# A change to a kernel

A Trainium2 kernel in Tile. Each change is traced through the code before it is run; then its result is given, and at the end why.

## The inputs

From the reference program:

~~~python
D_MODEL = 2048
BATCH = 1
SEQ = 128
DEPTH = 1
DEC_BATCH = 1
DEC_SEQ = 256
PAST_LEN = 128
GRID_W = 64
GLA_HEADS = 4
GLA_DK = 128
GLA_DV = 256
GLA_KEY_WIDTH = GLA_HEADS * GLA_DK
GLA_VAL_WIDTH = GLA_HEADS * GLA_DV
GLA_RANK = 16
GLA_TAU = 16.0
FOURIER_GROUPS = 4
FOURIER_GROUP_DIM = 256
FOURIER_WIDTH = FOURIER_GROUPS * FOURIER_GROUP_DIM
IN_COLS = 2 * GLA_KEY_WIDTH + 2 * GLA_VAL_WIDTH + 2 * GLA_RANK + FOURIER_WIDTH
FFN_HIDDEN = ((8 * D_MODEL + 3 * 256 - 1) // (3 * 256)) * 256
N_MOD = 6
EPS = 1e-6
kernel_name = "hybrid_gla_fnet_diffusion_step"
_drawn_inputs = setup_inputs
def setup_inputs(seed: int = 0) -> dict:
    key = jax.random.key(seed)
    ks = jax.random.split(key, 32)
    f32 = jnp.float32
    nrm = lambda i, shape, s: (jax.random.normal(ks[i], shape, f32) * s)
    gain = lambda i, shape: 1.0 + 0.05 * jax.random.normal(ks[i], shape, f32)
    st_shape = (DEC_BATCH, DEPTH, GLA_HEADS, GLA_DK, GLA_DV)
    return {
        'x_prompt': nrm(0, (BATCH, SEQ, D_MODEL), 1.0),
        'x_sample': nrm(1, (DEC_BATCH, DEC_SEQ, D_MODEL), 1.0),
        'state_gla_fwd': nrm(2, st_shape, 1.0),
        'state_gla_bwd': nrm(3, st_shape, 1.0),
        'c': nrm(4, (DEC_BATCH, D_MODEL), 1.0),
        'c_ctx': nrm(5, (D_MODEL,), 1.0),
        'w_ada': nrm(6, (DEPTH, D_MODEL, N_MOD * D_MODEL), D_MODEL ** -0.5),
        'b_ada': nrm(7, (DEPTH, N_MOD * D_MODEL), 0.02),
        'norm_pre_mix': gain(8, (DEPTH, D_MODEL)),
        'norm_post_mix': gain(9, (DEPTH, D_MODEL)),
        'norm_pre_ffn': gain(10, (DEPTH, D_MODEL)),
        'norm_post_ffn': gain(11, (DEPTH, D_MODEL)),
        'w_in': nrm(12, (DEPTH, D_MODEL, IN_COLS), D_MODEL ** -0.5),
        'w_a2_fwd': nrm(13, (DEPTH, GLA_RANK, GLA_KEY_WIDTH), GLA_RANK ** -0.5),
        'b_a_fwd': nrm(14, (DEPTH, GLA_KEY_WIDTH), 0.1),
        'w_a2_bwd': nrm(15, (DEPTH, GLA_RANK, GLA_KEY_WIDTH), GLA_RANK ** -0.5),
        'b_a_bwd': nrm(16, (DEPTH, GLA_KEY_WIDTH), 0.1),
        'gla_out_norm': gain(17, (DEPTH, GLA_HEADS, GLA_DV)),
        'w_br_gla': nrm(18, (DEPTH, GLA_VAL_WIDTH, D_MODEL), GLA_VAL_WIDTH ** -0.5),
        'w_br_four': nrm(19, (DEPTH, FOURIER_WIDTH, D_MODEL), FOURIER_WIDTH ** -0.5),
        'w_gate': nrm(20, (DEPTH, D_MODEL, 2 * D_MODEL), D_MODEL ** -0.5),
        'b_gate': nrm(21, (DEPTH, 2 * D_MODEL), 0.02),
        'w_out': nrm(22, (DEPTH, D_MODEL, D_MODEL), D_MODEL ** -0.5),
        'w_ffn_gate': nrm(23, (DEPTH, D_MODEL, FFN_HIDDEN), D_MODEL ** -0.5),
        'w_ffn_up': nrm(24, (DEPTH, D_MODEL, FFN_HIDDEN), D_MODEL ** -0.5),
        'w_ffn_down': nrm(25, (DEPTH, FFN_HIDDEN, D_MODEL), FFN_HIDDEN ** -0.5),
    }
def setup_inputs(seed=0):
    import zlib
    import numpy as np
    out = dict(_drawn_inputs(seed))
    spreads = {}
    factors = {'state_gla_fwd': 6.813, 'state_gla_bwd': 6.951, 'gla_out_norm': 3.031, 'b_gate': 8.0}
    for name, (base, spread) in spreads.items():
        noise = np.random.default_rng([zlib.crc32(name.encode()), seed]).standard_normal(out[name].shape)
        drawn = base * np.exp(spread * noise) if base else spread * noise
        out[name] = __import__('jax').numpy.asarray(drawn.astype(out[name].dtype))
    for name, factor in factors.items():
        out[name] = (out[name] * factor).astype(out[name].dtype)
    return out
~~~

## The kernel

This version passes the check below. Parts that the changes do not touch are left out, as marked.

~~~python
import math
from contextlib import ExitStack
import numpy as np
import concourse.bass as bass
import concourse.tile as tile
from concourse import mybir
from concourse._compat import with_exitstack
from concourse.masks import make_identity
F32 = mybir.dt.float32
F32R = mybir.dt.float32r
U32 = mybir.dt.uint32
AF = mybir.ActivationFunctionType
ALU = mybir.AluOpType
PSUM = bass.MemoryType.PSUM
DRAM = bass.MemoryType.DRAM
ENG = mybir.EngineType
P = 128
D = 2048
KT = D // P
TC = 128
TL = 256
T = TC + TL
CH = 64
NH = 4
DK = 128
DV = 256
TAU = 16.0
EPS = 1e-6
FF = 5632
FT = FF // P
FC = 4
# ... lines 32 to 38 stand in the diff
C_SELS = 640
C_SELR = C_SELS + 2
C_COEF = C_SELR + 64
C_SEL3 = C_COEF + 2
HC, HL = TC // 2 + 1, TL // 2 + 1
HT = HC + HL
C_CE = C_SEL3 + 96
C_CS = C_CE + 4 * 129
C_OD = C_CS + 2 * P
C_CT = C_OD + 4 * 129
NC = C_CT + 2 * (HT + HL)
def _constants():
# ... lines 51 to 53 left out
    same = (j // CH) == (i // CH)
# ... lines 55 to 74 left out
    for g in range(4):
        at = C_CE + 129 * g
        c[:, at : at + P] = np.roll(ce[:, :P], 32 * g, axis=1)
        c[:, at + P] = ce[:, P]
# ... lines 79 to 82 left out
    places = [[(0, n) for n in range(HC)] + [(1, n) for n in range(HL)]]
    places.append([(0, n) for n in range(1, HC - 1)] + [(1, n) for n in range(1, HL - 1)])
    for m, wave in enumerate((np.cos, np.sin)):
        for r_, (seg, n) in enumerate(places[m]):
            N, first = ((TC, 0), (TL, HC))[seg]
# ... lines 88 to 90 left out
            at = C_CT + m * (HT + HL) + (first if r_ < P else HT)
            c[r_ % P, at : at + N // 2 + 1] = v
    return c
@with_exitstack
def tile_step(ctx: ExitStack, tc: tile.TileContext, a, o):
    nc = tc.nc
    PE, ACT, DVE, POOL, SP = nc.tensor, nc.scalar, nc.vector, nc.gpsimd, nc.sync
    ctx.enter_context(nc.allow_non_contiguous_dma(reason="small column loads"))
    const = ctx.enter_context(tc.tile_pool(name="const", bufs=1))
    actp = ctx.enter_context(tc.tile_pool(name="actp", bufs=1))
    wp = ctx.enter_context(tc.tile_pool(name="wp", bufs=4))
    dram = ctx.enter_context(tc.tile_pool(name="dram", bufs=1, space=DRAM))
# ... lines 103 to 105 left out
    POOL.memset(spad, 0.0)
    eps_t = const.tile([P, 1], F32, name="eps_t")
    ones = const.tile([P, P], F32, name="ones")
    POOL.memset(eps_t, EPS)
    POOL.memset(ones, 1.0)
# ... lines 111 to 122 left out
    ctx.enter_context(tc.manual_schedule(engines={ENG.PE, ENG.Activation, ENG.DVE, ENG.Pool}))
    segs = ((0, TC, 0), (TC, T, 1))
    def alloc_A():
        return tuple(actp.tile([P, KT, T], F32R, tag=f"A_{n}", name=f"A_{n}") for n in ("hi", "lo"))
    def alloc_r(t, name):
        return tuple(actp.tile([P, 8, T], F32R, tag=f"{t}_{n}", name=f"{name}_{n}") for n in ("hi", "lo"))
    def halves(t):
        tl = [actp.tile([P, 8, T], F32, tag=f"{t}_{n}", name=f"{t}{n}") for n in ("hi", "lo")]
        return lambda k: tl[k // 8][:, k % 8, :], tl
# ... lines 132 to 157 stand in the diff
        if b == "o":
            srcs += two(a["w_in"], 8 + i)
        elif b == "b":
            folded.add(len(srcs))
            srcs.append(a["w_br_four"][i])
        else:
            srcs.append(a["w_br_gla"][i])
    for i in range(KT):
        srcs += two(a["w_out"], i)
    HEAD = 3
# ... lines 168 to 170 left out
    first = [two(a["w_" + kind], j) for kind, _, j in ffn_order[:HEAD]]
    srcs += [f[g] for g in range(2) for f in first]
    for kind, _, j in ffn_order[HEAD:]:
        srcs += two(a["w_" + kind], j)
    srcs = iter(enumerate(srcs))
    raws, ready = [], []
    spare_raws, depth = [], [0]
    def load(raw=None):
        n, src = next(srcs, (0, None))
        if src is not None:
            spare = spare_raws.pop() if raw is None and spare_raws else None
            if spare:
                raw = spare.tile([P, G], F32, tag="raw3", name="raw3", bufs=3)
            elif raw is None:
                raw = wp.tile([P, G], F32, tag="raw", name="raw", bufs=2)
            dst = raw if len(src.shape) == 2 else raw.rearrange("p (n x) -> p n x", n=src.shape[1])
            SP.dma_start(dst, src)
            raws.append((raw, 1 if n in folded else 2 if n in across else 0, spare))
    fold_in = []
    def fold(raw):
        ws = fold_in[0].tile([P, 2, 4, P], F32, tag="ws", name="ws")
        w = raw.rearrange("p (g i c) -> p i g c", g=4, i=2)
        DVE.tensor_add(ws[:, 0], w[:, 0], w[:, 1])
        DVE.tensor_sub(ws[:, 1], w[:, 1], w[:, 0])
        return ws.rearrange("p i g c -> p (i g c)")
# ... lines 196 to 198 left out
    wq = const.tile([P, KT, 4], F32, name="wq")
    def fold_across(raw):
        x, y = raw.rearrange("p (g i x) -> i p g x", g=2, i=2)
        DVE.tensor_sub(y, x, y)
        DVE.scalar_tensor_tensor(x, x, 2.0, y, op0=ALU.mult, op1=ALU.subtract)
        n, h = divmod(next(crossed), 2)
        ACT.copy(
            wq[:, 2 * n : 2 * n + 2, 2 * h : 2 * h + 2],
            raw.rearrange("p (g i k c) -> p i c k g", g=2, i=2, k=2)[:, 1, 0],
        )
    def split(at=None, eng=DVE, hold=False, defer=None):
        if raws:
            raw, pairs, spare = raws.pop(0)
            if spare and depth[0] > 2:
                spare_raws.append(spare)
            if pairs == 2:
                fold_across(raw)
            while low_due:
                low_due.pop()()
            hi, lo = (
                p.tile([P, G], F32R, tag=t, name=n, bufs=b)
                for n, (p, t, b) in zip(("whi", "wlo"), at or ((wp, "whi", 4), (wp, "wlo", 4)))
# ... lines 221 to 223 left out
            def rest():
                ACT.copy(hi, raw)
                sub = lambda: eng.tensor_sub(lo, raw, hi.bitcast(F32))
                sub() if defer is None else defer.append(sub)
                ready.append((hi, lo))
            if pairs == 2:
                ACT.copy(hi, raw)
                low_due.append(lambda: (DVE.tensor_sub(lo, raw, hi.bitcast(F32)), ready.append((hi, lo))))
            elif pairs and hold:
                half_done.append(rest)
# ... lines 234 to 238 left out
    def push(at=None, eng=DVE, hold=False):
        if not depth[0]:
            load()
        while len(raws) < depth[0]:
            load()
        split(at, eng, hold)
    def take():
        return ready.pop(0)
    def grab(hold=False):
        w = take()
        push(hold=hold)
# ... lines 250 to 253 left out
    def gemm(dst, w, x, kts, n=P, n0=0, k0=0, first=True, last=True):
# ... lines 255 to 260 left out
    def products(w, todo, by_tile=False):
        order = [(x, y) for x in ((0, 1),) for y in todo] if by_tile else [((0,), y) for y in todo] + [((1,), y) for y in todo]
        for ws, (dst, stat, mov, first, last) in order:
# ... lines 264 to 272 left out
    def proj(pool, x, dst, side=None):
        p = pool.tile([P, T], F32, tag="mm", name="pmm")
        for g in range(2):
            gemm(p, grab(), x, 8, k0=8 * g, first=g == 0, last=g == 1)
            if g:
                dst(p)
            step(side)
    def paced(gen, rate):
        due = 0.0
# ... lines 282 to 288 left out
    def split_act(hi, lo, src):
        ACT.copy(hi, src)
        DVE.tensor_sub(lo, src, hi.bitcast(F32))
# ... lines 292 to 299 left out
        for _ in range(n):
            PE.matmul(dst, ones, spad.rearrange("p a b -> p (a b)")[:, 0:T], start=True, stop=True)
    def rsqrt(dst, src, scale):
        ACT.activation(dst, src, AF.Sqrt, bias=eps_t[:, 0:1], scale=scale)
        DVE.reciprocal(dst, dst)
    def rows(pool, dst, r, bufs=2):
# ... lines 306 to 308 left out
        PE.matmul(dst, ones, dg, start=True, stop=True)
    hT = alloc_A()
    psm = ctx.enter_context(tc.tile_pool(name="psm", bufs=3, space=PSUM))
    pss = ctx.enter_context(tc.tile_pool(name="pss", bufs=5, space=PSUM))
    with ExitStack() as s:
        pa = s.enter_context(tc.tile_pool(name="pa", bufs=1))
        pb = s.enter_context(tc.tile_pool(name="pb", bufs=2))
# ... lines 316 to 355 left out
        scr = actp.tile([P, 8, T], F32, tag="B_lo", name="scr")
        pv = [psm.tile([P, 512], F32, tag="mm", name="pv") for _ in range(3)]
        pv += [pss.tile([P, 512], F32, tag="side", name="pv") for _ in range(3)]
        pgm = pss.tile([P, 512], F32, tag="side", name="pgm")
        pgv, pmod = pgm[:, 0:256], pgm[:, 256:512]
        px = pss.tile([P, T], F32, tag="side", name="px")
        def gemv(kb, ks=range(KT)):
# ... lines 363 to 371 left out
        def vprod(kb, w, parts, ts=range(3)):
# ... lines 373 to 378 left out
            for j, t, g in order:
                x_, w_ = js[j]
# ... lines 381 to 386 left out
        def flush(acc, first, dst=None, bank=px):
# ... lines 388 to 391 left out
        def xprod(u, kb, w, bank=px):
            def mm():
                for j, (x_, w_) in enumerate(passes(w)):
                    PE.matmul(bank, w_[:, u * P : (u + 1) * P], hT[x_][:, kb, :], start=j == 0, stop=j == 2)
            return mm, lambda dst=None: flush(xacc[u], kb == 0, dst, bank)
        def lrprod(kb):
            def mm():
# ... lines 399 to 402 left out
            return mm, lambda dst=None: flush(lracc, kb == 0, dst)
# ... lines 404 to 430 left out
        for kb in range(KT):
# ... lines 432 to 439 left out
            todo = []
            if kb > 4 and kb % 4 == 2:
                todo.append(lrprod(kb - 6))
            both = kb > 2
# ... lines 444 to 474 left out
            pm = pb.tile([P, 2, 2], F32, tag="pm", name="pm", bufs=2)
# ... lines 476 to 494 left out
            if kb:
                split_act(hT[0][:, kb, :], hT[1][:, kb, :], hf)
            else:
                ACT.copy(rstd, px)
                DVE.tensor_sub(hT[1][:, kb, :], hf, hT[0][:, kb, :].bitcast(F32))
# ... lines 500 to 504 left out
            if both:
                for mm, _ in xs:
                    mm()
                for _, fl in reversed(xs):
# ... lines 509 to 516 left out
        qk = actp.tile([P, 8, T], F32, tag="C_hi", name="qk")
        lrmm, lrflush = lrprod(KT - 4)
        lrmm()
        lrflush(qk[:, 7, :])
        push()
        vr = [actp.tile([P, 3, 1024], F32R, tag=t, name="vr") for t in ("B_hi", "B_lo")]
        for t in range(3):
            vprod(KT - 1, prev[0], range(3), (t,))
            if t < XU:
                mm, fl = xprod(t, KT - 1, prev[1])
                mm()
                fl(qk[:, t, :])
            for g in range(2):
                cs = slice(512 * g, 512 * g + 512)
                split_act(vr[0][:, t, cs], vr[1][:, t, cs], pv[2 * t + g])
            if t:
                push()
    adap = ctx.enter_context(tc.tile_pool(name="adap", bufs=1))
    def ada_tail(pr, m, half):
        ev = adap.tile([P, 256], F32, tag="adev", name="adev")
        ACT.copy(ev, pr)
        yield
        pt = pss.tile([P, 2, P], F32, tag="side", name="ptm")
        for b in range(2):
            PE.transpose(pt[:, b, :], ev[:, b * P : (b + 1) * P], ident)
        src = pt.rearrange("p b (j r) -> p j b r", r=32)
        mh = mods[:, m, 8 * half : 8 * half + 8, :]
        for c in range(2):
            DVE.tensor_copy(mh[:, :, c].rearrange("p (j b) -> p j b", b=2), src[:, :, :, c])
        bc = lambda v: v[:, 8 * half : 8 * half + 8].unsqueeze(2).to_broadcast([P, 8, 2])
        DVE.tensor_add(mh, mh, bc(bsc1[:, 1, :] if m == 4 else cols[:, m, :]))
        w1 = {2: 1, 4: 2, 5: 3}.get(m)
        if w1 is not None:
            DVE.tensor_mul(mh, mh, bc(norms[:, w1, :]))
    def ada_rest(todo):
        for m, half in todo:
            acc = adap.tile([P, 2, 1024], F32, tag="adacc", name="adacc")
            for k in range(KT):
                w = adap.tile([P, 1024], F32, tag="adaw", name="adaw", bufs=2)
                SP.dma_start(w, a["w_ada"][m - 2, half, k])
                for c in range(2):
                    if k == 0:
                        DVE.tensor_scalar_mul(acc[:, c, :], w, spad[:, k, c : c + 1])
                    else:
                        DVE.scalar_tensor_tensor(
                            acc[:, c, :], w, spad[:, k, c : c + 1], acc[:, c, :], op0=ALU.mult, op1=ALU.add,
                        )
                yield
            yield
            pr = pss.tile([P, 256], F32, tag="side", name="pr")
            for c in range(2):
                for j in range(4):
                    PE.matmul(
                        pr[32 * j : 32 * j + 32, :], selr[:, 32 * c : 32 * c + 32],
                        acc[:, c, j * 256 : (j + 1) * 256], start=c == 0, stop=c == 1,
# ... lines 572 to 592 stand in the diff
        DVE.tensor_add(t, *(x[:, k : k + 2, :].bitcast(F32) for x in hT))
        ACT.copy(r[:, :, 0 : HC + 1 : HC], t[:, :, 0 : TC + 1 : TC])
        for lo, n, e in ((0, TC, 0), (TC, TL, HC)):
            h, o = n // 2, HT + (0 if lo == 0 else HC - 2)
# ... lines 597 to 610 stand in the diff
        cg = actp.tile([P, 8 * T], F32R, tag="C_lo", name="cg")
        tri, a2, lr = cg[:, 0:512], cg[0:98, 768:1792], cg[0:98, 7 * T : 8 * T]
        part = pg.tile([P, 512], F32R, name="a2part")
        raw3 = [pg.tile([P, 768], F32, tag=t, name="raw3") for t in ("la", "lah", "lal")]
        SP.dma_start(raw3[0][:, 0:640], a["consts"][:, 0:640])
# ... lines 616 to 621 left out
        mask = pg.tile([P, 2, CH], U32, name="mask")
        ss = pg.tile([P, 3, 4], F32, name="ss")
# ... lines 624 to 627 left out
        def gla():
            def split2(tags, src):
                out = [pg.tile([P, src.shape[1], src.shape[2]], F32R, tag=t, name="part") for t in tags]
                split_act(*out, src)
                return out
            def mm3(dst, w, x, first, last):
                for j, (wi, xi) in enumerate(((0, 0), (0, 1), (1, 0))):
                    PE.matmul(dst, w[wi], x[xi], start=first and j == 0, stop=last and j == 2)
            for h in range(NH):
                vh = [[v[:, t, h * DV : (h + 1) * DV] for v in vr] for t in range(3)]
                kr = pss.tile([P, 3, P], F32, tag="side", name="kr")
                for t in range(3):
                    PE.transpose(kr[:, t, :], kT[:, h, t * P : (t + 1) * P], ident)
                krs = pg.tile([P, 3, P], F32, tag="krs", name="krs")
                ACT.copy(krs, kr)
                att = pg.tile([P, 3, P], F32, tag="att", name="att")
                POOL.memset(att, 0.0)
                s0 = []
                for d in range(2):
                    s0.append(pg.tile([P, 1, DV], F32, tag=f"s0{d}", name="s0"))
                    SP.dma_start(s0[d], a["s0"][d, h])
                yield
                qin, kin, kcr, kout, dec = [], [], [], [], []
                z = [pss.tile([P, n, 2, P], F32, tag="side", name="z") for n in (2, 1)]
# ... lines 652 to 656 left out
                yield
                la = pg.tile([P, 3, 2, P], F32, tag="la", name="la")
                lap = [la[:, 0:2], la[:, 2:3]]
                for n in range(2):
                    ACT.activation(lap[n], z[n], AF.Abs)
                ACT.activation(la, la, AF.Exp, scale=-1.0)
                ACT.activation(la, la, AF.Ln, bias=1.0)
                for n in range(2):
                    DVE.scalar_tensor_tensor(lap[n], z[n], 0.0, lap[n], op0=ALU.min, op1=ALU.subtract)
                lah, lal = (pg.tile([P, 3, 2, P], F32R, tag=t, name=t) for t in ("lah", "lal"))
                split_act(lah, lal, la)
                yield
                if h == 0:
                    yield
                    yield
                for d in range(2):
                    bT = pss.tile([P, T], F32, tag="side", name="bT")
                    for t in range(3):
                        for j, l in enumerate((lah, lal)):
# ... lines 676 to 679 left out
                    sx = pss.tile([P, 2, P], F32, tag="side", name="sx")
                    for j, l in enumerate((lah, lal)):
# ... lines 682 to 684 left out
                    eb = pg.tile([P, T], F32, tag=f"eb{d}", name="eb")
                    ACT.activation(eb, bT, AF.Exp)
                    ki = pg.tile([P, T], F32, tag=f"ki{d}", name="ki")
# ... lines 688 to 694 left out
                    last = 0 if d else CH - 1
# ... lines 696 to 709 left out
                for d in range(2):
                    ats.append(pss.tile([P, 3, CH], F32, tag="side", name="at"))
# ... lines 712 to 714 left out
                cr = pss.tile([P, 3, CH], F32, tag="side", name="cr")
# ... lines 716 to 726 left out
                yield
                am = pg.tile([P, 3, CH], F32, tag="am", name="am")
                POOL.memset(am, 0.0)
# ... lines 730 to 733 left out
                yield
                for d in range(2):
                    ACT.copy(att[hf(d), :, (1 - d) * CH : (2 - d) * CH], cr[hf(d)])
# ... lines 737 to 739 left out
                yield
                kp = [split2((f"koh{d}", f"kol{d}"), kout[d]) for d in range(2)]
                apt = pg.tile([P, 2, 3, P], F32R, tag="la", name="ap")
                ap = [apt[:, 0], apt[:, 1]]
                split_act(*ap, att)
                yield
                qpt = [pg.tile([P, 2, 3, P], F32R, tag=t, name="qp") for t in ("lah", "lal")]
                qp = [[q[:, d] for q in qpt] for d in range(2)]
                for d in range(2):
                    split_act(*qp[d], qin[d].rearrange("p (t i) -> p t i", t=3))
                sp = [split2((f"s0h{d}", f"s0l{d}"), s0[d]) for d in range(2)]
                S = {}
                for d in range(2):
                    for n in range(2):
                        t = n * (1 + d)
                        dl = pss.tile([P, DV], F32, tag="side", name="dl")
                        mm3(dl, [k[:, n, :] for k in kp[d]], vh[t], True, True)
                        new = pg.tile([P, 1, DV], F32, tag=f"S{d}{n}", name="S")
                        if n == 0:
                            ACT.copy(new[:, 0, :], dl)
# ... lines 760 to 765 left out
                    yield
                for t in range(3):
                    po = pss.tile([P, DV], F32, tag="side", name="po")
# ... lines 769 to 773 left out
                    ACT.copy(on(t, h), po.rearrange("p (a b) -> p a b", a=2))
                    junk = pg.tile([P, DV], F32, tag="krs", name="junk")
                    ACT.activation(junk, po, AF.Square, accum_out=ss[:, t, h : h + 1])
                    yield
            rs = pg.tile([P, 3, 4], F32, name="rs")
            ACT.activation(rs, ss, AF.Sqrt, bias=eps_t[:, 0:1], scale=1.0 / DV)
            DVE.reciprocal(rs, rs)
            for t in range(3):
                for h in range(NH):
                    z = on(t, h)
                    DVE.tensor_scalar_mul(z, z, rs[:, t, h : h + 1])
# ... lines 785 to 792 stand in the diff
        DVE.tensor_sub(lr[64:96], plr[64:96, :], lr[64:96].bitcast(F32))
        POOL.memset(lr[96:98].bitcast(F32), 1.0)
        DVE.tensor_copy(tri, raw3[0][:, 0:512])
        DVE.tensor_copy(mask, raw3[0][:, C_MASK : C_MASK + 2 * CH].rearrange("p (a b) -> p a b", a=2))
        for c in range(2):
            dst = a2.rearrange("p (h d j) -> p d h j", d=2, j=P)[:, c]
            raw, up = (x.rearrange("p (h j) -> p h j", j=P) for x in (raw3[1 + c][0:98, 0:512], part[0:98]))
# ... lines 800 to 834 stand in the diff
        fold_in.append(pc)
        pw = 448
        d2 = pc.tile([P, 2 * pw], F32R, name="d2")
        cd = pc.tile([P, NC - C_CE], F32, name="cd")
        SP.dma_start(cd, a["consts"][:, C_CE:NC])
        table = lambda at, n, rows=P: cd[0:rows, at - C_CE : at - C_CE + n]
        eT, dT, pnr = [], [], []
        def places():
            cl = actp.tile([P, 6 * pw + HT], F32R, tag="C_lo", name="edT")
            pairs = [x[:, n * pw : n * pw + 2 * HT] for x, k in ((cl, 6), (d2, 2)) for n in range(k)]
            eT.extend(pairs[:4])
            dT.extend(pairs[4:])
# ... lines 847 to 857 stand in the diff
                return lo + P * n, min(hi, lo + P * n + P)
            def turned(h, m):
                y = pc.tile([P, 2, 2, P], F32, tag="hr" if m else "ht", name="yq")
                for n in range(2):
                    lo, hi = rows_of(m, n)
                    r_ = hi - lo
                    pp = pss.tile([P, 2, 129], F32, tag="side", name="pp")
                    for k in range(2):
                        g = 2 * h + k
                        if m == 0:
                            PE.matmul(pp[0:r_, k, :], X[g][:, lo:hi], table(C_CE + 129 * g, 129), start=True, stop=False)
                            PE.matmul(pp[0:r_, k, :], xq[:, lo:hi], table(C_OD + 129 * g, 129), start=False, stop=True)
                        else:
                            off = (P - 32 * g) % P
                            PE.matmul(pp[0:r_, k, 0:P], X[g][:, lo:hi], table(C_CS + off, P), start=True, stop=True)
                    ACT.copy(y[0:r_, n], pp[0:r_, :, 0:P])
# ... lines 874 to 877 left out
            def along(m, pe, stat):
                _, _, at = parts[m]
                r_ = rows_of(m, 1)[1] - rows_of(m, 1)[0]
                PE.matmul(pe, stat(0, P), table(C_CT + at, HT), start=True, stop=False)
                PE.matmul(pe[:, HC:HT], stat(1, r_), table(C_CT + at + HT, HL, r_), start=False, stop=True)
            for h in range(2):
                for m, dst in enumerate((eT, dT)):
                    y = turned(h, m)
                    yield
                    for k in range(2):
                        pe = pss.tile([P, HT], F32, tag="side", name="pe")
                        along(m, pe, lambda n, r_: y[0:r_, n, k, :])
                        split_act(dst[2 * h + k][:, 0:HT], dst[2 * h + k][:, HT:], pe)
                    if h == 1 and m == 0:
                        pn = pss.tile([P, HT], F32, tag="side", name="pn")
                        along(0, pn[0:96], lambda n, r_: nyq[0:r_, n, :])
                        ACT.copy(pnr[0][0:96], pn[0:96])
                        DVE.tensor_sub(pnr[0][64:96], pn[64:96], pnr[0][64:96].bitcast(F32))
        def nyq_weights():
            n = D // 2
            for h in range(2):
                wr = pc.tile([P, n], F32, tag="ws", name="wr")
                POOL.memset(wr, 0.0)
                for g in range(4):
                    src = a["w_br_four"][8 * h : 8 * h + 8, 32 * g : 32 * g + 1, (2 * g + 1) * P : (2 * g + 2) * P]
                    SP.dma_start(
                        wr[g : g + 65 : 32, :].rearrange("p (i c) -> p i c", c=P),
                        src.rearrange("i p c -> p i c").to_broadcast([3, 8, P]),
                    )
                    if g % 2:
                        yield
                w = wn[:, n * h : n * h + n]
                ACT.copy(w, wr)
# ... lines 911 to 992 stand in the diff
        def gate_of():
            u = next(gorder, None)
            if u is not None:
                b, i = u
                g = pm.tile([P, T], F32, tag="gate", name="gate", bufs=4)
# ... lines 998 to 1004 stand in the diff
            if raw_gates and (u is None or len(raw_gates) > 1):
                g = raw_gates.pop(0)
                ACT.activation(g, g, AF.Sigmoid)
# ... lines 1008 to 1014 stand in the diff
                    c = slice(512 * m + k * P, 512 * m + (k + 1) * P)
                    PE.matmul(pf[:, 0 : 2 * HT], w[0][:, c], x[k], start=k == 0, stop=False)
                    PE.matmul(pf[:, 0:HT], w[1][:, c], x[k][:, 0:HT], start=False, stop=m == 1 and k == 3)
                if m == 0:
                    PE.matmul(pf[:, 0:HT], wn[0:96, i * P : (i + 1) * P], pnr[0][0:96], start=False, stop=True)
                ACT.copy(d[:, m], pf[:, HT : 2 * HT])
                DVE.tensor_add(d[:, m], d[:, m], pf[:, 0:HT])
            g, _ = gates.pop(("b", i))
            for lo, n, base in ((0, TC, 0), (TC, TL, HC)):
                h = n // 2
                DVE.tensor_add(y[:, lo : lo + h], d[:, 0, base : base + h], d[:, 1, base : base + h])
                DVE.tensor_sub(
                    y[:, lo + h : lo + n], d[:, 0, base + h : base : -1], d[:, 1, base + h : base : -1],
                )
            DVE.tensor_mul(y, y, g)
# ... lines 1030 to 1047 stand in the diff
                    mT = alloc_A()
                p = psm.tile([P, T], F32, tag="mm", name="pmm")
                gemm(p, grab(hold=True), oT, 8)
                g, y = gates.pop((b, i))
                DVE.tensor_mul(g, g, p)
                DVE.tensor_add(y, y, g)
                settle()
# ... lines 1055 to 1065 stand in the diff
        pe = s.enter_context(tc.tile_pool(name="pe", bufs=2))
        hid_of = lambda: tuple(
            pe.tile([P, FC, T], F32R, tag=f"hid_{n}", name=f"hid_{n}", bufs=1) for n in ("hi", "lo")
        )
        ep = [pe.tile([P, 512], F32, name=f"ep{n}", bufs=1) for n in range(6)]
        pd_stack = s.enter_context(ExitStack())
        pd = pd_stack.enter_context(tc.tile_pool(name="pd", bufs=2))
# ... lines 1073 to 1078 left out
        def add_sq(total, src, first):
            sq = total if first else pd.tile([P, T], F32, tag="sq", name="sq")
            ACT.activation(sq, src, AF.Square)
            return None if first else sq
        def wout(p, i):
# ... lines 1084 to 1089 left out
            else:
                DVE.tensor_add(qs[0], qs[0], sq0)
                pr = pd.tile([P, T], F32, tag="pr", name="pr")
                DVE.tensor_mul(pr, mg32(i), x1(i))
                DVE.tensor_add(qs[1], qs[1], pr)
                DVE.tensor_add(qs[2], qs[2], sq2)
        def wout_last(p, i):
            sq0, sq2 = (pd.tile([P, T], F32, tag="sq", name="sq") for _ in range(2))
            pr = pd.tile([P, T], F32, tag="pr", name="pr")
# ... lines 1099 to 1102 left out
            return sq0, pr, sq2
        rate[0] = 0.7
# ... lines 1105 to 1107 left out
        for i in range(KT):
            p = psm.tile([P, T], F32, tag="mm", name="pmm")
            for g in range(2):
# ... lines 1111 to 1113 left out
                else:
                    w = take()
                    if raw2 is None:
# ... lines 1117 to 1128 left out
                gemm(p, w, mT, 8, k0=8 * g, first=g == 0, last=g == 1)
# ... lines 1130 to 1134 left out
                step(ada)
            if i == KT - 4:
                for _ in ada_gen:
                    pass
        E0, S0, S12 = (pss.tile([P, 2, 3, 64], F32, tag="side", name="pst") for _ in range(3))
# ... lines 1140 to 1147 left out
        prow, prow2 = (pss.tile([P, T], F32, tag="side", name="prow") for _ in range(2))
# ... lines 1149 to 1153 left out
        hp = [psm.tile([P, T], F32, tag="mm", name="pmm") for _ in range(HEAD - 1)]
# ... lines 1155 to 1179 left out
        hp.insert(0, pss.tile([P, T], F32, tag="side", name="pmm"))
# ... lines 1181 to 1190 left out
        zt = [pss.tile([P, T], F32, tag="side", name="z") for _ in range(2)]
        zx = psm.tile([P, T], F32, tag="mm", name="zx")
# ... lines 1193 to 1251 left out
        slots = [t[:, n, :] for t, k in (
            (actp.tile([P, 3, G], F32, tag="C_hi", name="u012"), 3), (actp.tile([P, 3, G], F32, tag="C_lo", name="u345"), 3),
            (adap.tile([P, 2, G], F32, tag="adacc", name="u67"), 2),
        ) for n in range(k)]
# ... lines 1256 to 1266 left out
        def left_sums():
# ... lines 1268 to 1272 left out
            def parts(dst, src):
# ... lines 1274 to 1302 left out
        for _, src in srcs:
# ... lines 1304 to 1318 left out
                e[3] = wp.tile([P, G], F32, tag="raw", name="raw", bufs=2)
# ... lines 1320 to 1377 left out
        def ada_last():
            m = 5
            acc, wt = (adap.tile([P, 2, 512], F32, tag="adaw", name=n, bufs=2) for n in ("acc5", "w5"))
            for q in range(4):
# ... lines 1382 to 1394 left out
                pr = psm.tile([P, P], F32, tag="mm", name="pr")
# ... lines 1396 to 1406 left out
                pt = psm.tile([P, P], F32, tag="mm", name="ptm")
# ... lines 1408 to 1425 left out
            p = psm.tile([P, T], F32, tag="mm", name="pmm")
# ... lines 1427 to 1438 left out
                bank[c, n] = pss.tile([P, 512], F32, tag="side", name="pgu")
# ... lines 1440 to 1470 left out
        def turn_hid(dst, t, pool, tag):
            pt = pool.tile([P, FC, P], F32, tag=tag, name="ptr")
# ... lines 1473 to 1489 left out
        rate[0] = 0.85
        ada = paced(ada_last(), rate)
        pd_tiles, hid_last, x1b, done = None, None, None, 0
        for kind, c, i in steps[:-4]:
# ... lines 1494 to 1501 left out
            if kind == "D":
# ... lines 1503 to 1511 left out
                todo = [
# ... lines 1513 to 1548 left out
        s.enter_context(tc.manual_schedule(engines={ENG.PE, ENG.Activation, ENG.DVE, ENG.Pool, ENG.SP}))
# ... lines 1550 to 1552 left out
        ws = []
# ... lines 1554 to 1584 left out
        py = {}
# ... lines 1586 to 1588 left out
            py[t, q] = pool.tile([P, 4, P], F32, tag="side" if pool is pss else "mm", name="py")
# ... lines 1590 to 1690 left out
    d["w_in"] = _tiles(np.concatenate([wi[:, :1024], wi[:, 2048:3072], fo], 1))
# ... lines 1692 to 1697 left out
    d["w_gate"] = _tiles(x["w_gate"][0])
# ... lines 1699 to 1729 left out
~~~

## The check

Each version is built for the chip and then run in the instruction-level simulator with its race detector on. The run must end, and the outputs must be finite and agree with the reference within bounds. A version can fail by a data race, a semaphore race, a deadlock, NaN or inf, wrong values, a read of memory that it has not written, or a refusal by the build. The simulator fills memory that was never written with NaN and refuses most reads of bytes that still belong to an earlier tile. Tile gives a tile its slot at its first write; tiles of one tag take their slots in the order in which the code first writes them, while other ready work may be reordered; a deadlock over slots is found when the kernel is built. The race detector takes semaphore waits and drains, with what follows from them, as order. Queue order serves between TensorE's matmuls and transposes, except in the row-tile case below; on another engine it does not order a compute instruction's write after an earlier compute instruction's read, whatever the distance. It also counts as data races, when nothing orders them, two engines on one PSUM bank and 32-partition quadrant, reads included; two matmuls from different row tiles of one tiling mode into one bank and quadrant; and two Pool instructions in which different Q7 cores both read or both write the same 16 partitions, the cores being counted from each operand's start partition. A wait on an engine's compute instruction covers its earlier compute instructions. Most reads of SBUF or PSUM bytes last written under another tensor's name are refused, padding included.

## Change 1, to the kernel above

~~~diff
--- before.py
+++ after.py
@@ -32,7 +32,8 @@
 NFC = FT // FC
 G = 1024
 XU = 2
-EARLY = 6
+GF = 26
+BF = 10
 GD = 256
 C_TRI = 0
 C_MASK = 512
@@ -132,26 +133,33 @@
     def two(w, i):
         return [w[i, 0], w[i, 1]]
     srcs = [a["w_v"][k] for k in range(KT)]
-    for i in range(XU, 8):
+    qk_order = [i for i in (4, 5, *range(XU, 4), 6, 7)]
+    for i in qk_order:
         srcs += two(a["w_in"], i)
-    for i in range(32):
+    for i in range(GF):
         srcs += two(a["w_gate"], i)
-    in_order = []
-    for i in range(EARLY):
-        in_order += [("f", n) for n in ((i,) if i < 4 else (2 * i - 4, 2 * i - 3))] + [("o", i)]
+    turns = 2 * (32 - GF)
+    after = [[] for _ in range(turns)]
+    for n in range(8):
+        after[n].append(("ends", n))
+        after[n + 1] += [("f", 0, n), ("parts", n + 1)]
+    left = turns - 9
+    for n in range(8):
+        after[9 + n * left // 8].append(("f", 1, n))
     across = set()
-    for b, n in in_order:
-        if b == "o":
-            srcs += two(a["w_in"], 8 + n)
-        for h in range(2 if b == "f" else 0):
+    for at, todo in enumerate(after):
+        srcs.append(a["w_gate"][GF + at // 2, at % 2])
+        for _, h, n in [x for x in todo if x[0] == "f"]:
             src = a["w_in"][16 + 4 * h : 20 + 4 * h, n // 4, :, 256 * (n % 4) : 256 * (n % 4) + 256]
             across.add(len(srcs))
             srcs.append(src.rearrange("n p x -> p n x"))
     fourier = iter(range(KT))
-    mix_order = [("o", i) for i in range(EARLY, 8)] + [("b", next(fourier)) for _ in range(3)]
+    mix_order = [("o", 0), ("o", 1)]
+    for i in range(2, 8):
+        mix_order += [("o", i)] + [("b", next(fourier)) for _ in range(BF * (i - 1) // 6 - BF * (i - 2) // 6)]
     for i in range(KT):
         mix_order.append(("a", i))
-        if i < KT - 3:
+        if i in (1, 2, 4, 6, 8, 10):
             mix_order.append(("b", next(fourier)))
     folded = set()
     for b, i in mix_order:
@@ -572,21 +580,15 @@
                     )
             yield from ada_tail(pr, m, half)
     def ada_gemv(m, half):
-        def fetch(k):
+        pr = pss.tile([P, 256], F32, tag="side", name="pr")
+        for k in range(KT):
             w = adap.tile([P, 1024], F32, tag="adaw", name="adaw", bufs=2)
             SP.dma_start(w, a["w_ada"][m - 2, half, k])
-            return w
-        w = fetch(0)
-        yield
-        pr = pss.tile([P, 256], F32, tag="side", name="pr")
-        for k in range(KT):
-            following = fetch(k + 1) if k < KT - 1 else None
             for j in range(4):
                 PE.matmul(
                     pr[32 * j : 32 * j + 32, :], spad[:, k, :], w[:, j * 256 : (j + 1) * 256],
                     start=k == 0, stop=k == KT - 1,
                 )
-            w = following
             yield
         yield from ada_tail(pr, m, half)
     def over_ends(k, t, r):
@@ -597,14 +599,15 @@
             hi = lo + n - 1
             DVE.tensor_add(r[:, :, e + 1 : e + 1 + h], t[:, :, lo + 1 : lo + 1 + h], t[:, :, hi : hi - h : -1])
             DVE.tensor_sub(r[:, :, o : o + h - 1], t[:, :, lo + 1 : lo + h], t[:, :, hi : hi - h + 1 : -1])
-    def over_parts(k, r, x):
-        split_act(*(y[:, k % 4 : k % 4 + 2, :] for y in x), r)
+    def over_parts(k, r):
+        x = hF[k // 4]
+        split_act(*(x[:, k % 4 : k % 4 + 2, n, :] for n in range(2)), r)
     gates_d = dram.tile([32, P, T], F32, name="gates_d")
     qT, kT = qk[:, 0:4, :], qk[:, 4:8, :]
     def on(t, h):
         return qk[:, h:8:4, t * P : (t + 1) * P]
     rate = [1.0]
-    ada_gen = ada_rest([(m, half) for m in (2, 3, 4) for half in range(2)][:5])
+    ada_gen = ada_rest([(m, half) for m in (2, 3) for half in range(2)])
     ada = paced(ada_gen, rate)
     with ExitStack() as s:
         pg = s.enter_context(tc.tile_pool(name="pg", bufs=1))
@@ -785,8 +788,7 @@
                 yield
         def keep(t, i):
             return lambda p: ACT.copy(t[:, i, :], p)
-        for i in range(XU, 4):
-            proj(psm, hT, keep(qT, i), ada)
+        proj(psm, hT, keep(kT, 0), ada)
         plr = pss.tile([P, T], F32, tag="side", name="plr")
         PE.matmul(plr[0:96, :], raw3[0][:, 640:736], qk[:, 7, :], start=True, stop=True)
         ACT.copy(lr[0:96], plr[0:96, :])
@@ -800,35 +802,97 @@
             ACT.copy(up, raw)
             DVE.tensor_scalar_mul(dst, up.bitcast(F32), coef[0:98, 1:2])
             DVE.scalar_tensor_tensor(dst, raw, coef[0:98, 0:1], dst.bitcast(F32), op0=ALU.mult, op1=ALU.add)
-        for i in range(4):
-            proj(psm, hT, keep(kT, i), ada)
         gl = gla()
-        hF = []
-        def ahead():
-            both = actp.tile([P, 2, 4, T], F32R, tag="C_lo", name="hF")
-            hF.extend(both[:, n] for n in range(2))
-            for k in range(0, 4, 2):
-                t, r = (pg.tile([P, 2, T], F32, tag=n, name=n) for n in ("la", "lah"))
-                over_ends(k, t, r)
-                over_parts(k, r, hF)
-                yield
-        pre = ahead()
+        summed = ada_gemv(4, 0)
         def side():
             while True:
-                if next(gl, 1) is None or next(pre, 1) is not None:
-                    next(ada, None)
-                yield
+                for n in range(4):
+                    next(gl, None)
+                    next(summed if n == 3 else ada, None)
+                    yield
         sd = side()
-        rate[0] = 1.0
-        for i in range(32):
-            def gate(p, i=i):
-                g = pg.tile([P, T], F32, tag="gz", name="gz", bufs=2)
+        for i in qk_order[1:]:
+            proj(psm, hT, keep(qk, i), sd)
+        def gate(pool, i):
+            def dst(p):
+                g = pool.tile([P, T], F32, tag="gz", name="gz", bufs=2)
                 ACT.activation(g, p, AF.Identity, bias=bgate[:, i : i + 1])
                 SP.dma_start(gates_d[i], g)
-            proj(psm, hT, gate, sd)
-        for g in (gl, pre):
+            return dst
+        for i in range(GF):
+            proj(psm, hT, gate(pg, i), sd)
+        for g in (gl, summed):
             for _ in g:
                 pass
+    X = []
+    parts = ((0, HT, 0), (HT, T, HT + HL))
+    fs = ctx.enter_context(ExitStack())
+    px = fs.enter_context(tc.tile_pool(name="px", bufs=1))
+    with ExitStack() as s:
+        more = s.enter_context(tc.tile_pool(name="more", bufs=1))
+        hF = [actp.tile([P, 4, 2, T], F32R, tag=t, name="hF") for t in ("C_lo", "B_hi", "B_lo")]
+        hF.append(more.tile([P, 4, 2, T], F32R, tag="hF", name="hF"))
+        spare_raws.extend([more] * 3)
+        depth[0] = 5
+        sums, folds = [], {}
+        def ends(n):
+            t, r = (more.tile([P, 2, T], F32, tag=z, name=z) for z in ("t", "r"))
+            over_ends(2 * n, t, r)
+            folds[n] = r
+        def across_n(h, n):
+            if n == 0:
+                sums[:] = [pss.tile([P, 2, hi - lo], F32, tag="side", name="pfo") for _ in range(2) for lo, hi, _ in parts]
+            w = take()
+            push()
+            w_of = [x.rearrange("p (g i k c) -> p i k g c", g=2, i=2, k=2) for x in w]
+            for k in range(2):
+                kt = 2 * n + k
+                x = hF[kt // 4][:, kt % 4]
+                for g in range(2):
+                    for i, (lo, hi, _) in enumerate(parts):
+                        p = sums[2 * g + i]
+                        PE.matmul(p, w_of[0][:, i, k, g, :], x[:, :, lo:hi], start=kt == 0, stop=False)
+                        PE.matmul(p[:, 0], w_of[1][:, i, k, g, :], x[:, 0, lo:hi], start=False, stop=kt == KT - 1)
+            if n == 7:
+                for g in range(2):
+                    X.append(px.tile([P, T], F32, tag="yb", name="X", bufs=4))
+                    for i, (lo, hi, _) in enumerate(parts):
+                        p = sums[2 * g + i]
+                        ACT.copy(X[-1][:, lo:hi], p[:, 1])
+                        DVE.tensor_add(X[-1][:, lo:hi], X[-1][:, lo:hi], p[:, 0])
+        def run_after():
+            for at, todo in enumerate(after):
+                for what, *n in todo:
+                    if what == "ends":
+                        ends(*n)
+                    elif what == "parts":
+                        if n[0] in folds:
+                            over_parts(2 * n[0], folds.pop(n[0]))
+                    else:
+                        if n[0] == 0 and n[1] in folds:
+                            over_parts(2 * n[1], folds.pop(n[1]))
+                        if n == [1, 5]:
+                            depth[0] = 2
+                            spare_raws.clear()
+                        across_n(*n)
+                yield
+        ra = run_after()
+        for i in range(GF, 32):
+            proj(psm, hT, gate(more, i), ra)
+        depth[0] = 0
+        xq = px.tile([P, HT], F32, name="xq")
+        POOL.memset(xq, 0.0)
+        qb = pss.tile([P, HT], F32, tag="side", name="pfq")
+        for kb in range(0, KT, 4):
+            for x_ in range(2):
+                for k in range(kb, kb + 4):
+                    q = 32 * (k % 4)
+                    PE.matmul(
+                        qb[q : q + 4, :], wq[:, k, :], hF[k // 4][:, k % 4, x_, 0:HT].bitcast(F32),
+                        start=kb == 0 and x_ == 0, stop=kb == KT - 4 and x_ == 1,
+                    )
+        for q in range(0, P, 32):
+            ACT.copy(xq[q : q + 4, :], qb[q : q + 4, :])
     four_d = dram.tile([KT, P, T], F32, name="four_d")
     with ExitStack() as s:
         pc = s.enter_context(tc.tile_pool(name="pc", bufs=1))
@@ -847,11 +911,7 @@
             pnr.append(cl[:, 6 * pw :])
         nyq = pc.tile([P, 2, 96], F32, name="nyq")
         POOL.memset(nyq, 0.0)
-        xq = pc.tile([P, HT], F32, name="xq")
-        POOL.memset(xq, 0.0)
         wn = pc.tile([P, D], F32R, name="wn")
-        X = []
-        parts = ((0, HT, 0), (HT, T, HT + HL))
         def dft():
             def rows_of(m, n):
                 lo, hi, _ = parts[m]
@@ -911,82 +971,26 @@
                 DVE.tensor_sub(w[32:64], wr[32:64], w[32:64].bitcast(F32))
                 yield
         df = dft()
+        summed = ada_gemv(4, 1)
+        rate[0] = 0.4
         def side():
             while True:
+                next(summed, None)
                 next(df, None)
                 next(ada, None)
                 yield
         sd = side()
         nw = nyq_weights()
-        rate[0] = 0.0
-        xb = [pss.tile([P, T], F32, tag="side", name="pfo") for _ in range(4)]
-        qb = pss.tile([P, HT], F32, tag="side", name="pfq")
         oT = alloc_r("B", "o")
-        due = []
-        def across_n(n):
-            for h in range(2):
-                w = take()
-                push()
-                four_w = [x.rearrange("p (g i k c) -> p i k g c", g=2, i=2, k=2) for x in w]
-                for w_ in range(2):
-                    for k in range(2):
-                        kt = 2 * n + k
-                        first, last = kt == 0 and w_ == 0, kt == KT - 1 and w_ == 1
-                        for x_ in range(2 - w_):
-                            mov = hF[x_][:, kt % 4, :]
-                            for g in range(2):
-                                for i, (lo, hi, _) in enumerate(parts):
-                                    PE.matmul(
-                                        xb[2 * h + g][:, lo:hi], four_w[w_][:, i, k, g, :], mov[:, lo:hi],
-                                        start=first and x_ == i == 0, stop=last and i == 1,
-                                    )
-                if h == 0:
-                    for k, r in due:
-                        over_parts(k, r, hF)
-                    due.clear()
-            for x_ in range(2):
-                for k in range(2 * n, 2 * n + 2):
-                    q = 32 * (k % 4)
-                    PE.matmul(
-                        qb[q : q + 4, :], wq[:, k, :], hF[x_][:, k % 4, 0:HT].bitcast(F32),
-                        start=k < 4 and x_ == 0, stop=k >= KT - 4 and x_ == 1,
-                    )
-            if 2 * n + 4 < KT:
-                t, r = (pc.tile([P, 2, T], F32, tag=z, name=z) for z in ("ht", "hr"))
-                over_ends(2 * n + 4, t, r)
-                due.append((2 * n + 4, r))
         def gcol(p, i):
-            pool, tag = (psm, "mm") if i < EARLY else (pss, "side")
-            pt = pool.tile([P, T], F32, tag=tag, name="pt")
+            pt = pss.tile([P, T], F32, tag="side", name="pt")
             for t in range(3):
                 PE.transpose(pt[:, t * P : (t + 1) * P], on(t, i // 2)[:, i % 2, :], ident)
             g = pc.tile([P, T], F32, tag="gs", name="gs")
             ACT.activation(g, p, AF.Silu)
             DVE.scalar_tensor_tensor(g, g, gnorm[:, i : i + 1], pt, op0=ALU.mult, op1=ALU.mult)
             split_act(oT[0][:, i, :], oT[1][:, i, :], g)
-        with ExitStack() as wide:
-            more = wide.enter_context(tc.tile_pool(name="more", bufs=1))
-            spare_raws.extend([more] * 3)
-            depth[0] = 5
-            for at, (b, n) in enumerate(in_order):
-                if b == "o":
-                    proj(psm, hT, lambda p: gcol(p, n))
-                else:
-                    across_n(n)
-                    if n % 2:
-                        next(nw, None)
-                if at == len(in_order) - 4:
-                    depth[0] = 2
-                    spare_raws.clear()
-            depth[0] = 0
         pm = s.enter_context(tc.tile_pool(name="pm", bufs=1))
-        for g in range(4):
-            X.append(pm.tile([P, T], F32, tag="yb", name="X", bufs=4))
-            ACT.copy(X[g], xb[g])
-        for q in range(0, P, 32):
-            ACT.copy(xq[q : q + 4, :], qb[q : q + 4, :])
-        for _ in nw:
-            pass
         places()
         gates, raw_gates = {}, []
         gorder = iter([u for u in mix_order if u[0] != "o"])
@@ -998,7 +1002,7 @@
                 SP.dma_start(g, gates_d[i + (16 if b == "b" else 0)])
                 y = None
                 if b == "a":
-                    y = pm.tile([P, T], F32, tag="yb", name="yb", bufs=4)
+                    y = px.tile([P, T], F32, tag="yb", name="yb", bufs=4)
                     SP.dma_start(y, four_d[i])
                 gates[u] = g, y
                 raw_gates.append(g)
@@ -1008,7 +1012,7 @@
         def four(i):
             w = grab(hold=True)
             d = pm.tile([P, 2, HT], F32, tag="fd", name="fd")
-            y = pm.tile([P, T], F32, tag="yb", name="y", bufs=4)
+            y = px.tile([P, T], F32, tag="yb", name="y", bufs=4)
             for m, x in enumerate((eT, dT)):
                 pf = (pss if m else psm).tile([P, 512], F32, tag="side" if m else "mm", name="pf")
                 for k in range(4):
@@ -1030,18 +1034,19 @@
             SP.dma_start(four_d[i], y)
             settle()
         mT, late = None, []
-        beside = ada_gemv(4, 1)
         for b, i in mix_order:
             if b == "o":
-                if i == EARLY + 1:
+                if i == 1:
                     gate_of()
                 proj(psm, hT, lambda p: gcol(p, i), sd)
-                if i == EARLY + 1:
+                next(nw, None)
+                if i == 1:
                     gate_of()
                 continue
             if b == "b":
-                for _ in df:
-                    pass
+                for g in (df, nw):
+                    for _ in g:
+                        pass
                 four(i)
             else:
                 if mT is None:
@@ -1055,11 +1060,9 @@
                 if late:
                     split_act(*late.pop())
                 late.append((mT[0][:, i, :], mT[1][:, i, :], y))
-                next(beside, None)
             gate_of()
-        for _ in beside:
-            pass
         split_act(*late.pop())
+    fs.close()
     mg32, _ = halves("B")
     x1, x1t = halves("C")
     with ExitStack() as s:
~~~

### Trace

1. Hunks in order.
- Constants: `EARLY` goes; `GF = 26`, `BF = 10` arrive.
- Source order: `qk_order` is 4,5,2,3,6,7; 26 gate blocks come first; `after` has 12 turns with half-blocks of gates and Fourier sources, all h=0 before h=1; `mix_order` becomes o0, o1, o2, b, ...
- `ada_gemv`: no prefetch; tag `adaw`, one `side` bank `pr`.
- `over_parts`: writes `hF[k // 4]`.
- `ada_rest`: four items instead of five.
- Projections: `keep(kT, 0)` first, the rest beside `gla`.
- New pools `px` (`yb`, `xq`) and `more` (`hF`, `t`, `r`, `gz`, `raw3`), with 4 `sums` banks.
- `pc` stage: `nyq_weights` is stepped inside the mix loop; the old across code goes; `gcol` always uses `side`.
- `four` and `gate_of` take `yb` from `px`; `ada_gemv(4, 1)` moves into `side()`; `fs.close()` is added.

2. Does `qk[:, 7, :]` survive until it is read? `proj(psm, hT, keep(kT, 0), ada)` writes row 4 only. The `plr` matmul reads row 7, and row 7 is first rewritten as the last of `qk_order[1:]` = 5,2,3,6,7. Head 0 needs rows 0 and 4. Head 1 needs row 5, written by the first projection beside `gl`. Rows 2, 3, 6 and 7 are written within ten side steps, while head 0 still has its printed yields: first, z, la, two extra, then am, att, kp, ap, S and po. No fault here.

3. Side banks (5). `summed` holds `pr` over sixteen turns. `gla` holds at most `ats` (2) and `cr` across the printed yields: four live, leaving one. `ada_rest`'s `pr` is emptied by `ACT.copy(ev, pr)` before its yield, so its `ptm` comes when `pr` is free. That fits on the printed lines; omitted lines could hold more.

4. `after`, run by hand. Turn 0: `ends 0`. Turn 1: `f 0 0`, `parts 1`, `ends 1`. At `f 0 0` key 0 is in `folds`, so `over_parts(0, ...)` writes `hF[0]` before its matmuls; `parts 1` finds nothing; `ends 1` then takes the one `r` slot, already read. Turn 8: `f 0 7`, after `over_parts(14)`. Turns 9, 10, 11 carry h=1 with n = 0-2, 3-5, 6-7. Sources follow the same loop: half gate block, then that turn's f items, and `proj` steps once after each `grab`. The streams match.

5. `more` and its raws: at `[1, 5]` `depth[0] = 2`, with four raws queued. Later splits are f5, the gate half of turn 11, f6 and f7: four pops, so every raw from `more` is used. PSUM: `p` is [P,2,194] fp32 = 1552 bytes, one bank; the moving operand has 388 columns; `start` occurs once per bank, and the second product goes into `p[:, 0]` with start=False. `hF` is 4*2*384*4 = 12288 bytes, the size of a C or B tag.

6. Space: actp 98304, wp 40960 and adap 17408 make 156672. `px` is 6144+776 and `more` is 12288+12288+3072+3072+3072 = 33792, total 197384 against about 212992. About 15 KB remain for `const`, part of which is unprinted; the printed ones are small.

7. Is `wq` still filled in the right places? `n, h = divmod(next(crossed), 2)`. The definition of `crossed` is left out, but it is unchanged. The passing order delivered (n,h) = (0,0),(0,1),(1,0)..., which needs 0,1,2,.... The new order delivers (0,0),(1,0),(2,0)... for h=0 first. The second folded block, kt 2-3 of groups 0-1, would then land at kt 0-1, groups 2-3. `xq` would pair the wrong activations and weights, and it enters cosine columns through `table(C_OD + ...)`. This points to finite wrong values, if the kernel gets as far as running.

8. `nyq_weights` and tag `ws`. `wr = pc.tile([P, n], F32, tag="ws", ...)` and `fold`'s `ws = fold_in[0].tile(..., tag="ws", ...)` share pool `pc`, whose `bufs=1`; neither call sets its own bufs. The old code ended with `for _ in nw: pass` before the mix loop. Its first b source was behind four o sources, and at most three splits can be ready, since `whi` has 4 slots and one is in use. So no fold met a live `wr`.

9. The new code calls `next(nw, None)` once after each "o". Call 1 (after o0) does the memset of `wr`, DMAs for g=0 and 1, then yields. Call 2 (after o1) does the DMAs for g=2 and 3, then yields. Only call 3 (after o2) reaches `ACT.copy(w, wr)` and `DVE.tensor_sub(w[32:64], wr[32:64], ...)`. Thus `wr` holds the only `ws` slot from after o0 until after o2.

10. When is the first b source folded? Mix sources are o0 (0,1), o1 (2,3), o2 (4,5), b (6), since `BF * 1 // 6 - 0` = 1. Each `grab` takes item j and splits item j + L, where L is the ready count. L is 1 to 3: `take` needs at least one, and four `whi` slots bound it. Item 6 is then split at item 3 (o1, g=1), item 4 (o2, g=0) or item 5 (o2, g=1). All lie after call 1 and before call 3.

11. Could the fold be deferred? The fold call itself is in omitted lines. `half_done` is chosen by `elif pairs and hold`, while `proj` uses `grab()` with hold False. `low_due` is printed for pairs == 2. So on these grabs the fold of pairs == 1 runs at once, starting with `DVE.tensor_add(ws[:, 0], ...)`.

12. That DVE add needs the `ws` slot. The slot is freed only after the DVE subtraction that reads `wr`, which is later in program order. `manual_schedule` names `ENG.DVE`, so the order is kept. The add waits for the release, and the release waits for a DVE instruction behind the add. The drain `for g in (df, nw)` before `four` comes too late.

13. Remaining places. `oT` in B waits for `hF[1]` and `hF[2]`, last read by the `qb` matmuls already issued. `places()` needs 2882 of 3072 words in C_lo. `fs.close()` follows the closing of `pc` and `pm`, in stack order.

14. Weighing: the `ws` cycle holds for every possible L and is met when slots are assigned at build. The misplaced `wq` would show only in a run. A slot deadlock is forecast first.

Verdict before the run: it deadlocks (chance of passing: 4 in 100).

### Result

The version deadlocked.

~~~text
DeadlockException: Deadlock detected!
Tile Chi_7701 (needed by I-7715, InstDMACopy from kernel.py::1077) is waiting for a slot of tag 'C_hi' of pool 'actp' (bufs=1); all of that tag's slots are held by qk_1326.
Tile raw_5833 (needed by I-5834, InstDMACopy from kernel.py::195) is waiting for a slot of tag 'raw' (without tag= or offset=, a tile's tag is its name) of pool 'wp' (bufs=2); all of that tag's slots are held by raw_5690, raw_5755.
Tile gate_6150 (needed by I-6151, InstDMACopy from kernel.py::1002) is waiting for a slot of tag 'gate' (without tag= or offset=, a tile's tag is its name) of pool 'pm' (bufs=4); all of that tag's slots are held by gate_5687, gate_5829, gate_5978, gate_6107.
Tile Clo_7702 (needed by I-7717, InstDMACopy from kernel.py::1077) is waiting for a slot of tag 'C_lo' of pool 'actp' (bufs=1); all of that tag's slots are held by edT_5565.
Tile ws_5759 (needed by I-5760, InstTensorTensor from kernel.py::201) is waiting for a slot of tag 'ws' (without tag= or offset=, a tile's tag is its name) of pool 'pc' (bufs=1); all of that tag's slots are held by wr_5683.
Tile adaw_5922 (needed by I-5923, InstDMACopy from kernel.py::586) is waiting for a slot of tag 'adaw' (without tag= or offset=, a tile's tag is its name) of pool 'adap' (bufs=2); all of that tag's slots are held by adaw_5863, adaw_5879.
Tile pp_5819 (needed by I-5820, InstMatmult from kernel.py::932) is waiting for a slot of tag 'side' of pool 'pss' (bufs=5); all of that tag's slots are held by pe_5803, pe_5808, pn_5813, pr_5597, pt_5788.
If the tiles on a line above must be live at the same time, raise bufs= for their tag or give some of them another tag.
  line 1723, in kernel: with _tile.TileContext(nc) as tc:
~~~

## Trying a fix

Steps 8 to 12 found it: `ws_5759`, `fold`'s add at line 201, waits on `wr_5683`. Draining `nw` after o0 precedes any fold. Also mended: step 7's `wq` order, and `summed`, stepped 16 times where its two `ada_tail` calls make 18.

~~~diff
--- before.py
+++ after.py
@@ -210,5 +210,5 @@
         DVE.tensor_sub(y, x, y)
         DVE.scalar_tensor_tensor(x, x, 2.0, y, op0=ALU.mult, op1=ALU.subtract)
-        n, h = divmod(next(crossed), 2)
+        h, n = divmod(next(crossed), 8)
         ACT.copy(
             wq[:, 2 * n : 2 * n + 2, 2 * h : 2 * h + 2],
@@ -1040,10 +1040,11 @@
                     gate_of()
                 proj(psm, hT, lambda p: gcol(p, i), sd)
-                next(nw, None)
+                for _ in nw:
+                    pass
                 if i == 1:
                     gate_of()
                 continue
             if b == "b":
-                for g in (df, nw):
+                for g in (df, summed):
                     for _ in g:
                         pass
~~~

Both `wr` tiles are read before source 6 can be split, so `ws` is free for the folds, at no cost in space. Draining `summed` before `four` fills `mods` for m = 4, half 1; by count `ada` then stands mid-block, not holding `adev`. `crossed` likely counts from 0, so dividing by 8 matches h before n. Residual risks are the unprinted pacing lines and faults that the build deadlock concealed. Chance of passing: 77 in 100.

The patched version passed the check.

The run confirms that draining `nw` after o0 cures the deadlock for the check; the patched version was not run on a chip. It gives up spreading `nw` over the later "o" turns and pacing `summed` past the first "b". A tag of its own for `wr` is another place, at 4096 bytes per partition. The words "two `ada_tail` calls" above are wrong: `ada_gemv` calls `ada_tail` once, and after the sixteen advances of its loop that one call takes two more, which makes the 18. The `summed` count assumes one advance per left-out `step`; where `ada` stands at the drain rests on the left-out lines of `paced`; `divmod` guesses at `crossed`. No run tested either alone.

## Why change 1 failed

The rule comes from the message and the code: a slot passes on only after its holder's last reader, so while all slots of a tag are held, the first write of its next tile must not stand ahead of the reader that frees a slot, on an engine kept in program order. Before the change, the drain of `nw` ahead of the mix loop kept the two users apart.

By the printed calls, a second rule applies: a generator without a final drain must get enough steps to finish its tail, where later code needs what the tail writes.

On a chip. The build stops while the instructions are being ordered, so no program exists and nothing reaches a chip.

The trace in hindsight. The forecast was right: steps 8 to 12 decided it. The message also settles step 11's doubt: the fold does ask for the slot while `wr` holds it. Step 7's forecast of wrong values is not borne out by any run: it rests on the left-out `crossed`, and the pass of the patched version does not show that its `divmod` hunk was needed. The verdict did not rest on that step. Missed: step 3 followed the first `summed`, but no step counted `ada_gemv(4, 1)`; the patched version drains it.

To carry over. When a generator that holds a slot across yields is stepped among other work, check whether another tile that needs that slot is first written between the holder's first write and its last read on an in-order engine. Where a final drain is removed, count the advances the generator needs, one more than its yields, against the steps it still gets.
